# A change to a kernel

A Trainium2 kernel in Tile. Each change is traced through the code before it is run; then its result is given, and at the end why.

## The inputs

From the reference program:

~~~python
D_MODEL = 1024
BATCH = 1
SEQ = 256
DEPTH = 1
DEC_BATCH = 1
DEC_SEQ = 2048
PAST_LEN = 128
HY_WIDTH = 512
N_ATTN_HEADS = 8
HEAD_DIM = 64
ATTN_WIDTH = N_ATTN_HEADS * HEAD_DIM
MIX_WIDTH = HY_WIDTH + ATTN_WIDTH
HY_ORDER = 2
HY_DIRS = 2
HY_EMB = 33
HY_BANDS = (HY_EMB - 1) // 2
HY_FILTER_HIDDEN = 64
HY_DECAY_SLOW = 3.07
HY_DECAY_FAST = 15.35
DILATED_BRANCHES = ((128, 1), (512, 4), (2048, 16))
ATTN_BLOCK = 64
D_FF = 2816
NORM_EPS = 1e-6
NEG_INF = -1e30
kernel_name = 'hybrid_hyena_dilated_alibi_encoder'
~~~

The reference program's inputs, by name, type and shape:

~~~text
x_prompt: float32 [1, 256, 1024]
x_sample: float32 [1, 2048, 1024]
c_prompt: float32 [1, 1024]
c_sample: float32 [1, 1024]
ada_w: float32 [1, 1024, 6144]
ada_b: float32 [1, 6144]
norm1_g: float32 [1, 1024]
w_in: float32 [1, 1024, 3072]
hy_short_w: float32 [1, 3, 1536]
hy_short_b: float32 [1, 1536]
hy_pos_w1: float32 [1, 33, 64]
hy_pos_b1: float32 [1, 64]
hy_sin_freq: float32 [1, 2, 64]
hy_pos_w2: float32 [1, 64, 64]
hy_pos_b2: float32 [1, 64]
hy_pos_w3: float32 [1, 64, 2048]
hy_decay: float32 [1, 2, 2, 512]
hy_skip: float32 [1, 2, 512]
hy_out_g: float32 [1, 512]
attn_out_g: float32 [1, 512]
w_out: float32 [1, 1024, 1024]
norm2_g: float32 [1, 1024]
ffn_w_gate: float32 [1, 1024, 2816]
ffn_w_up: float32 [1, 1024, 2816]
ffn_conv_w: float32 [1, 3, 2816]
ffn_conv_b: float32 [1, 2816]
ffn_w_down: float32 [1, 2816, 1024]
final_g: float32 [1024]
~~~

## The kernel

This version passes the check below. Parts that the changes do not touch are left out, as marked.

~~~python
import math
from contextlib import ExitStack
import numpy as np
import concourse.bass as bass
import concourse.tile as tile
from concourse import mybir
from concourse.masks import make_identity
from concourse._compat import with_exitstack
F32 = mybir.dt.float32
F32R = mybir.dt.float32r
AF = mybir.ActivationFunctionType
ALU = mybir.AluOpType
AX = mybir.AxisListType
PSUM = bass.MemoryType.PSUM
DRAM = bass.MemoryType.DRAM
P = 128
D = 1024
NT = 2304
LP, LS = 256, 2048
C = 512
NF = 22
EPS = 1e-6
REQ = ((0, LP), (LP, LS))
DILS = (1, 4, 16)
def _round12(x):
    x = np.ascontiguousarray(x, dtype=np.float32)
    b = x.view(np.uint32).astype(np.uint64)
    b = (b + 0x7FF + ((b >> 12) & 1)) & 0xFFFFF000
    return b.astype(np.uint32).view(np.float32)
def _hilo(x):
    x = np.asarray(x, dtype=np.float32)
    hi = _round12(x)
    return np.stack([hi, _round12(x - hi)])
def _dft(L):
    N = 2 * L
# ... lines 36 to 81 left out
def _feat(L):
    f = np.float32
    t = np.arange(L, dtype=f)
    tn = t / f(max(L - 1, 1))
    nb = 16
    step = np.arange(nb - 1, dtype=f) / f(nb - 1)
    bands = np.concatenate([f(1e-4) * (f(1) - step) + f(15) * step, np.array([15], f)]).astype(f)
    ang = (f(2.0 * math.pi / L) * t[:, None]) * bands[None, :]
    return np.concatenate([tn[:, None], np.cos(ang), np.sin(ang)], axis=-1).astype(f)
def _features():
    def order(L):
        nh = L // 128
        return _feat(L).reshape(64, 2, nh, 33).transpose(2, 1, 0, 3).reshape(L, 33)
    fp, fs = order(LP), order(LS)
    halves = [np.concatenate([fp[h * 128:(h + 1) * 128], fs[h * 1024:(h + 1) * 1024]]) for h in range(2)]
    return np.ascontiguousarray(np.transpose(np.stack(halves), (2, 0, 1)))
def _slopes():
    return np.array([2.0 ** (-(h + 1)) for h in range(8)], np.float32)
def _attn_bias():
    s = _slopes()[:, None, None]
    def mk(rel, ok, dil):
        b = s * (np.abs(rel) * dil).astype(np.float32)[None]
        return np.where(ok[None], b, np.float32(1e30)).astype(np.float32)
# ... lines 105 to 116 left out
    def cols(v):
        return np.ascontiguousarray(v.reshape(-1, P).T)
# ... lines 119 to 151 left out
    for r, (_, L) in enumerate(REQ):
# ... lines 153 to 155 left out
class Hybrid:
    def __init__(self, tc, a, y):
        self.tc, self.nc, self.a, self.y = tc, tc.nc, a, y
    def pool(self, st, name, bufs=1, space=None, side=None):
        kw = {} if space is None else {"space": space}
        if space is not DRAM:
            kw["reuse_waits"] = "tile"
        if side is not None:
            kw["side"] = side
        return st.enter_context(self.tc.tile_pool(name=name, bufs=bufs, **kw))
    def sub(self, eng, lo, x, hi):
        eng.tensor_tensor(out=lo, in0=x, in1=hi.bitcast(F32), op=ALU.subtract)
    def mm3(self, out, wh, wl, xh, xl, first, last):
        mm = self.nc.tensor.matmul
        mm(out, wh, xh, start=first, stop=False)
        mm(out, wh, xl, start=False, stop=False)
        mm(out, wl, xh, start=False, stop=last)
    def setup(self, st):
# ... lines 174 to 176 left out
        self.ident = cp.tile([P, P], F32, name="ident")
        make_identity(nc, self.ident)
        self.ones = cp.tile([P, P], F32, name="ones")
        nc.vector.memset(self.ones, 1.0)
        self.eps = cp.tile([P, 1], F32, name="eps")
        nc.vector.memset(self.eps, EPS)
        def ld(name, shape):
            t = cp.tile(shape, F32, name="c_" + name)
            nc.sync.dma_start(out=t, in_=a[name])
            return t
# ... lines 187 to 192 left out
        self.mod = cp.tile([P, 6, 8, 2], F32, name="mod")
        self.ga = cp.tile([P, 2, 8, 2], F32, name="ga")
        d = self.dr
        self.tok = {k: d.tile([NT, C], F32, name="d_" + k) for k in ("hv", "x1", "x2", "av", "hy")}
        self.qT = d.tile([C, NT], F32, name="d_qT")
        self.kT = d.tile([C, NT], F32, name="d_kT")
        self.Od = [d.tile([NT, 4, 132], F32, name=f"d_O{b}") for b in range(3)]
        self.rnc = [[d.tile([1, C], F32, name=f"d_rnc{r}{o}") for o in range(2)] for r in range(2)]
        self.x1T = d.tile([P, 8, 2, NT // 2], F32, name="d_x1T")
        self.opT = d.tile([P, 7, 4, NT // 2], F32, name="d_opT")
    def weave(self, streams, until=None):
        live = [x for x in streams if x[0] is not None]
        while live:
            x = min(live, key=lambda y: (y[2] + 0.5) / y[1])
            x[2] += 1
            try:
                next(x[0])
            except StopIteration:
                g, x[0] = x[0], None
                live.remove(x)
                if until is not None and g is until:
                    return
    def ada_finish(self, s):
        nc = self.nc
        md = self.mod[:, s]
        nc.vector.tensor_tensor(out=md, in0=md, in1=self.ada_b[:, 8 * s:8 * s + 8].unsqueeze(2).broadcast_to([P, 8, 2]),
                                op=ALU.add)
        if s in (1, 4):
            g = self.gains[:, s // 4]
            nc.vector.scalar_tensor_tensor(out=self.ga[:, s // 4], in0=md, scalar=1.0,
                                           in1=g.unsqueeze(2).broadcast_to([P, 8, 2]), op0=ALU.add, op1=ALU.mult)
    def ada_tensor(self, pool, psp):
        nc = self.nc
        ps = [psp.tile([P, 512], F32, tag=t, name="adaps", bufs=2) for t in ("ps", "ps", "pf")]
        for j in range(8):
            raw = pool.tile([P, 1536], F32, tag="ada", name="ada", bufs=4)
# ... lines 229 to 232 left out
        row = pool.tile([2, 1536], F32, tag="adar", name="adar", bufs=1)
        for c in range(3):
            nc.scalar.copy(row[:, 512 * c:512 * c + 512], ps[c][0:2])
        pt = psp.tile([P, 512], F32, tag="pf", name="adat", bufs=2)
# ... lines 237 to 241 left out
    def ada_rows(self, pool):
        nc = self.nc
        t = pool.tile([P, 2, 1024], F32, name="crows")
        nc.scalar.dma_start(out=t, in_=self.a["c_rows"].rearrange("r n -> (r n)").partition_broadcast(P))
        nc.scalar.activation(t, t, AF.Silu)
        return t
    def ada_vector(self, s, pool, rows, bufs, ms=range(8)):
        nc = self.nc
        for m in ms:
            raw = pool.tile([P, 1024], F32, tag="adat", name="adat", bufs=bufs)
            nc.sync.dma_start(out=raw, in_=self.a["ada_t"][s, m])
            junk = pool.tile([P, 1024], F32, tag="adaj", name="adaj", bufs=1)
            for r in range(2):
                nc.vector.tensor_tensor_reduce(out=junk, in0=raw, in1=rows[:, r], scale=1.0, scalar=0.0, op0=ALU.mult,
                                               op1=ALU.add, accum_out=self.mod[:, s, m, r:r + 1])
            yield
    def sin_layer(self, wp, ps, n, b, sf, out, tagp):
        nc = self.nc
        v = nc.vector
        u = wp.tile([P, 384], F32, tag="su", name=tagp + "u", bufs=2)[:, :n]
        k = wp.tile([P, 384], F32, tag="sk", name=tagp + "k", bufs=2)[:, :n]
# ... lines 263 to 274 left out
    def filters(self, psp):
        nc, a = self.nc, self.a
        self.fA = [[self.dr.tile([P, L // 64, C], F32, name=f"d_fA{r}{o}") for o in range(2)]
                   for r, (_, L) in enumerate(REQ)]
        with ExitStack() as st:
            hp = self.pool(st, "f_h", side="left")
            Hh = hp.tile([P, NT], F32R, name="Hh")
            Hl = hp.tile([P, NT], F32R, name="Hl")
            with ExitStack() as s2:
                wp = self.pool(s2, "f_mlp", side="left")
                w1 = wp.tile([33, 64], F32, name="w1")
                w2 = wp.tile([P, 64], F32, name="w2")
                pb = wp.tile([P, 4], F32, name="pb")
                ft = wp.tile([33, 2, 1152], F32, name="ft")
# ... lines 289 to 292 left out
                for q in range(3):
                    cs = slice(384 * q, 384 * q + 384)
                    h1, h2 = (wp.tile([P, 384], F32, tag=t, name=t, bufs=2) for t in ("h1", "h2"))
                    hh, hl = (wp.tile([P, 384], F32R, tag=t, name=t, bufs=2) for t in ("hh", "hl"))
                    ps = psp.tile([P, 512], F32, tag="pf", name="mlp1", bufs=2)
# ... lines 298 to 300 left out
                    ps = psp.tile([P, 512], F32, tag="pf", name="mlp2", bufs=2)
# ... lines 302 to 305 left out
                    nc.scalar.copy(hh, h2)
                    self.sub(nc.vector, hl, h2, hh)
                    for src, dst in ((hh, Hh), (hl, Hl)):
                        s = src.bitcast(F32)
# ... lines 310 to 324 left out
            for r in range(2):
                f1.append(cp.tile([P, 2, 2, P], F32R, name=f"fkt{r}"))
                nc.gpsimd.dma_start(out=f1[r], in_=a[f"f1_{r}"][:, 1:3])
                tn.append(cp.tile([P, REQ[r][1] // 128], F32, name=f"tn{r}"))
                nc.sync.dma_start(out=tn[r], in_=a[f"tn_{r}"])
            for o in range(2):
                ab = fp.tile([P, 1024], F32, tag="absd", name="absd")
                w3s = fp.tile([P, 1024], F32R, tag="W3s", name="W3s")
                oc = slice(1024 * o, 1024 * o + 1024)
                nc.sync.dma_start(out=ab, in_=a["decay"][oc].partition_broadcast(P))
                for d in range(2):
                    w3 = fp.tile([P, C], F32, tag="w3", name="w3")
# ... lines 337 to 340 left out
                    nc.scalar.copy(w3s[:, dc], w3)
                    self.sub(nc.vector, w3s[64:128, dc], w3[64:128], w3s[64:128, dc])
                nc.scalar.activation(ab, ab, AF.Abs)
                for r in (1, 0):
# ... lines 345 to 347 left out
    def filter_unit(self, r, o, cp, wp, psp, hsl, w3s, ab, f1, tn):
# ... lines 349 to 352 left out
        A = self.fA[r][o]
        def step1(n2, F):
            hi = wp.tile([P, C], F32R, tag="fhi", name="fhi", bufs=3)
            lo = wp.tile([P, C], F32R, tag="flo", name="flo", bufs=3)
            nc.scalar.copy(hi, F)
            self.sub(nc.gpsimd, lo, F, hi)
            ps = psp.tile([P, 512], F32, tag="pf", name="fs1", bufs=2)
            w = f1[:, 1 if n2 == 0 else 0]
            self.mm3(ps, w[:, 0], w[:, 1], hi, lo, True, True)
            ae = wp.tile([P, C], F32, tag="fae", name="fae", bufs=3)
            nc.scalar.copy(ae, ps)
            nc.sync.dma_start(out=A[:, n2, :], in_=ae)
        acc = cp.tile([P, C], F32, tag="acc", name="acc", bufs=2)
        nc.gpsimd.memset(acc, 0.0)
        def halves(q, F):
            for d in range(2):
                E = wp.tile([P, C], F32, tag="fE", name="fE", bufs=2)
                cs = slice(d * C, (d + 1) * C)
                nc.scalar.activation(E, ab[:, cs], AF.Exp, scale=tn[:, q:q + 1])
                ps = psp.tile([P, 512], F32, tag="ps", name="fw3")
# ... lines 373 to 381 left out
        for grp in sched:
            F = {}
            for q in grp:
                for h in range(2):
                    n2 = q + h * nh
                    F[n2] = wp.tile([P, C], F32, tag="fF", name=f"F{n2}", bufs=6)
# ... lines 388 to 390 left out
            for n2, t in F.items():
                t2 = wp.tile([P, C], F32, tag="fabs", name="fabs", bufs=2)
                nc.scalar.activation(t2, t, AF.Abs)
                nc.gpsimd.tensor_tensor(out=acc, in0=acc, in1=t2, op=ALU.add)
            if grp == (0,):
                ps = psp.tile([P, 512], F32, tag="pf", name="fnr", bufs=2)
                nc.tensor.matmul(ps[0:1, :], self.ones[:, 0:1], acc, start=True, stop=True)
                nr = wp.tile([1, C], F32, tag="fnr", name="fnr", bufs=1)
# ... lines 399 to 401 left out
                rn = wp.tile([1, C], F32, tag="fnr", name="frn", bufs=1)
# ... lines 403 to 407 left out
    PASS = (
# ... lines 409 to 412 left out
    RW = 386
    OWN = ((0, 768), (768, 1536), (1536, 2304))
    def segs(self, c0, n):
        out = []
        for r, (off, L) in enumerate(REQ):
            s, e = max(c0, off), min(c0 + n, off + L)
            if s < e:
                out.append((r, s - c0, e - c0))
        return out
    def x_tile(self, wp, c0, n, j):
        x = wp.tile([P, 2, self.RW], F32, tag="x", name="x", bufs=self.XB)[:, :, :n]
        self.nc.sync.dma_start(out=x, in_=self.a["xT"][:, j:j + 2, c0:c0 + n])
        return x
    def x_rstd(self, psp, acc, c0, n):
        nc = self.nc
        rs = self.rs[:, c0:c0 + n]
        ps = psp.tile([P, 512], F32, tag="pt", name="rsps", bufs=2)[:, :n]
        for k in range(2):
            nc.tensor.matmul(ps, self.ones, acc[:, k], start=(k == 0), stop=(k == 1))
        nc.scalar.activation(rs, ps, AF.Sqrt, scale=1.0 / D, bias=self.eps)
        nc.vector.reciprocal(rs, rs)
    def input_rstd(self, wp, w2, psp, p):
        nc = self.nc
        c0, c1 = sum(self.PASS[p - 1][1]), sum(self.PASS[p][1])
        for s0, s1 in ((c0, (c0 + c1) // 2), ((c0 + c1) // 2, c1)):
            n = s1 - s0
            acc = w2.tile([P, 2, self.RW], F32, tag="rsacc", name="rsacc", bufs=1)[:, :, :n]
            for j in range(0, 8, 2):
# ... lines 441 to 443 left out
                else:
                    nc.scalar.activation(x, x, AF.Square)
                    nc.gpsimd.tensor_tensor(out=acc, in0=acc, in1=x, op=ALU.add)
            self.x_rstd(psp, acc, s0, n)
            yield
    def normed(self, x, c0, n):
        self.nc.vector.tensor_tensor(out=x, in0=x, in1=self.rs[:, c0:c0 + n].unsqueeze(1).broadcast_to([P, 2, n]),
                                     op=ALU.mult)
    def first_input(self, wp, w2, psp):
        nc = self.nc
        X = []
        for i, (c0, n) in enumerate(self.PASS[0]):
            acc = w2.tile([P, 2, self.RW], F32, tag="rsacc", name="rsacc", bufs=1)[:, :, :n]
            for j in range(0, 8, 2):
# ... lines 458 to 461 left out
                else:
                    sq = wp.tile([P, 772], F32, tag="u", name="sq", bufs=2).rearrange("p (k n) -> p k n", k=2)[:, :, :n]
# ... lines 464 to 469 left out
    def modulate(self, X, both=False):
        nc = self.nc
        for i, j, c0, n, x in X:
            for k in range(2):
                for r, s, e in self.segs(c0, n):
                    xs = x[:, k, s:e]
                    ga, sh = self.ga[:, 0, j + k, r:r + 1], self.mod[:, 0, j + k, r:r + 1]
                    if both and k:
                        nc.vector.tensor_scalar(out=xs, in0=xs, scalar1=ga, scalar2=sh, op0=ALU.mult, op1=ALU.add)
                    else:
                        nc.scalar.activation(xs, xs, AF.Identity, scale=ga, bias=sh)
        return X
    def modulated(self, wp, p):
        X = []
        for i, (c0, n) in enumerate(self.PASS[p]):
            for j in range(0, 8, 2):
                x = self.x_tile(wp, c0, n, j)
                self.normed(x, c0, n)
                X.append((i, j, c0, n, x))
        return self.modulate(X)
    def split(self, hp, X, H):
        nc = self.nc
        for i, j, _, n, x in X:
            hi = hp.tile([P, 2, self.RW], F32R, tag=f"hh{i}{j}", name="hThi")[:, :, :n]
            lo = hp.tile([P, 2, self.RW], F32R, tag=f"hl{i}{j}", name="hTlo")[:, :, :n]
            nc.scalar.copy(hi, x)
            self.sub(nc.vector, lo, x, hi)
            H[i] += [(hi[:, k], lo[:, k]) for k in range(2)]
    XB = 8
    def load_w(self, wp, src, k, tag, n=8, raws=3, bufs=2):
        nc = self.nc
        raw = wp.tile([P, 8, P], F32, tag="wraw", name=tag + "raw", bufs=raws)[:, :n]
        nc.sync.dma_start(out=raw, in_=src)
        hi = wp.tile([P, 8, P], F32R, tag="whi", name=tag + "hi", bufs=bufs)[:, :n]
        lo = wp.tile([P, 8, P], F32R, tag="wlo", name=tag + "lo", bufs=bufs)[:, :n]
        nc.scalar.copy(hi, raw)
        self.sub(nc.vector, lo, raw, hi)
        return hi, lo
    def project(self, hp, wp, w2, psp, ms, H=None):
        nc, a = self.nc, self.a
        pending = []
        def flush():
            while pending:
                pending.pop(0)()
        def to_tokens(src, dst, o0, o1, k):
            def go():
                for t0 in range(0, 6, 3):
                    ps = psp.tile([P, 512], F32, tag="pt", name="pjt", bufs=2)
                    for t in range(3):
                        nc.tensor.transpose(ps[:, t * P:(t + 1) * P], src[:, (t0 + t) * P:(t0 + t + 1) * P],
                                            self.ident)
                    if t0 == 0:
                        tt = wp.tile([P, 6, P], F32, tag="tt", name="tt", bufs=2)
                    nc.vector.tensor_copy(tt[:, t0:t0 + 3], ps[:, :3 * P].rearrange("p (t c) -> p t c", c=P))
                nc.sync.dma_start(out=dst[o0:o1].rearrange("(t p) c -> p t c", p=P)[:, :, k * P:(k + 1) * P], in_=tt)
            return go
        for p in range(3):
            if p == 0 and H is None:
                X = self.modulated(wp, 0)
            if p or H is None:
                H = [[], []]
                self.split(hp, X, H)
            yield
            o0, o1 = self.OWN[p]
            base = self.PASS[p][0][0]
            for m in ms:
                wh, wl = self.load_w(wp, a["w_in"][m], m, "wi", raws=2)
                u = wp.tile([P, 772], F32, tag="u", name="u", bufs=2)
                for (c0, n), hs in zip(self.PASS[p], H):
                    ps = psp.tile([P, 512], F32, tag="ps", name="pj")
# ... lines 540 to 557 left out
                yield
                if p < 2 and m == ms[2] and w2 is not None:
                    yield from self.input_rstd(wp, w2, psp, p + 1)
                if p < 2 and m == ms[5]:
                    X = self.modulated(wp, p + 1)
        flush()
    def short_conv(self, wp, u, base, o0, o1, m):
        nc = self.nc
        c = wp.tile([P, 768], F32, tag="cv", name="cv", bufs=2)
        for r, (off, L) in enumerate(REQ):
# ... lines 568 to 570 left out
            w = self.short[:, m]
            nc.gpsimd.tensor_scalar(out=c[:, s - o0:e - o0], in0=u[:, s - base:e - base], scalar1=w[:, 1:2],
                                    scalar2=w[:, 3:4], op0=ALU.mult, op1=ALU.add)
            s2 = max(s, off + 1)
# ... lines 575 to 580 left out
    def time_major(self, t, r, q):
        off, L = REQ[r]
        nh = L // 128
        v = t[off:off + L].rearrange("(i h n) c -> h i n c", h=2, n=nh)
        return [v[h, :, q:q + 2] for h in range(2)]
    def ring(self, wp, name, dt=F32):
        return wp.tile([P, 2, C], dt, tag="hr", name=name, bufs=self.HR)
    HR = 4
    def hyena_first(self, wp, psp, r, An, n, z):
        nc = self.nc
        f1 = self.hc[r][0]
        for k in range(2):
            S = self.ring(wp, "hS", F32R)
            for h in range(2):
                own, oth = slice(64 * h, 64 * h + 64), slice(64 - 64 * h, 128 - 64 * h)
                nc.scalar.copy(S[own, h], z[own, k])
                self.sub(nc.vector, S[oth, h], z[own, k], S[own, h])
            ae = self.ring(wp, "hae")
            for h in range(2):
                ps = psp.tile([P, C], F32, tag="hpt", name="hs1", bufs=1)
# ... lines 601 to 605 left out
    def hyena_second(self, wp, psp, r, o, A, B):
        nc = self.nc
        n2c = REQ[r][1] // 64
        rnc = wp.tile([P, C], F32, tag="hrn", name="hrn", bufs=1)
# ... lines 610 to 616 left out
        for g in range(n2c + 1):
            cur = None
            if g < n2c:
                i = g % 2
                if i == 0:
                    gs = slice(g, g + 2)
                    tab = wp.tile([P, 2, 2, P], F32, tag="htab", name="htab", bufs=2)
# ... lines 624 to 626 left out
                    xk = wp.tile([P, 2, C], F32, tag="hk", name="hk", bufs=1)
                    nc.sync.dma_start(out=xk, in_=Kg[:, gs])
                ps = psp.tile([P, C], F32, tag="hps", name="hs2k")
                nc.tensor.matmul(ps, tab[:, i, 0], xk[:, i], start=True, stop=True)
                K = wp.tile([P, C], F32, tag="hK", name="hK", bufs=2)
                nc.vector.tensor_tensor(out=K, in0=ps, in1=rnc, op=ALU.mult)
                ps = psp.tile([P, C], F32, tag="hps", name="hs2z")
                nc.tensor.matmul(ps, tab[:, i, 0], xz[:, i], start=True, stop=True)
                t1 = wp.tile([P, C], F32, tag="ht1", name="ht1", bufs=3)
                t2 = wp.tile([P, C], F32, tag="ht2", name="ht2", bufs=1)
# ... lines 637 to 640 left out
                v.tensor_tensor(out=t2[up], in0=ps[up], in1=K[lo_], op=ALU.mult)
                nc.gpsimd.tensor_tensor(out=t1, in0=t1, in1=t2, op=ALU.add)
                cur = (g, tab, t1)
                yield
            if prev is not None:
                g2, tb, pp = prev
                ps = psp.tile([P, C], F32, tag="hpt", name="hs3", bufs=1)
# ... lines 648 to 655 left out
    def hyena(self, wp, psp, r):
# ... lines 657 to 660 left out
        A = [self.dr.tile([P, n2c, C], F32, name=f"d_hA{r}{o}") for o in range(2)]
        B = [self.dr.tile([n2c * P, C], F32, name=f"d_hB{r}{o}") for o in range(2)]
        An = [x.rearrange("m (h n) c -> n m h c", h=2) for x in A]
        def rows_in(t, q0, name):
            z = wp.tile([P, 2, C], F32, tag="hz", name=name, bufs=2)
            for h, rows in enumerate(self.time_major(t, r, q0)):
                nc.sync.dma_start(out=z[64 * h:64 * h + 64], in_=rows)
            return z
        for q0 in range(0, nh, 2):
            yield from self.hyena_first(wp, psp, r, An[0], q0, rows_in(self.tok["hv"], q0, "hz"))
        for o in range(2):
            yield from self.hyena_second(wp, psp, r, o, A[o], B[o])
            Bm = B[o].rearrange("(m h n) c -> n m h c", h=2, n=nh)
            for q0 in range(0, nh, 2):
                x = rows_in(self.tok["x2" if o else "x1"], q0, "hg")
                for k in range(2):
                    D = self.ring(wp, "hD")
                    nc.sync.dma_start(out=D, in_=Bm[q0 + k])
                    ps = psp.tile([P, C], F32, tag="hpt", name="hs4", bufs=1)
# ... lines 680 to 688 left out
    def hyena_consts(self, cp):
        nc, a = self.nc, self.a
        self.hc = []
        for r in range(2):
            f1 = cp.tile([P, 2, P], F32R, name=f"hf1{r}")
            nc.gpsimd.dma_start(out=f1, in_=a[f"f1_{r}"][:, 0])
            gi = cp.tile([P, 64], F32, name=f"hgi{r}")
            nc.sync.dma_start(out=gi, in_=a[f"gi_{r}"])
            self.hc.append((f1, gi))
# ... lines 698 to 712 left out
    def attention_values(self, wp, b, cs):
        nc = self.nc
        dil = DILS[b]
        vt = wp.tile([P, 22, P], F32, tag="aV", name="aV", bufs=2)
# ... lines 717 to 745 left out
    def attention(self, wp, psS, psT, psO):
        nc, a = self.nc, self.a
        q1, q2 = [], []
        def scores(heads, g, i, blk, ot, bias, b):
            r, kind, _ = g
            res, j, nb = blk
            dil = DILS[b]
            off, L = REQ[r]
            ps = psS.tile([P, 2, 256], F32, tag="aS", name="aS")
            sb = wp.tile([P, 2, 256], F32, tag="aP", name="aP", bufs=2)
            for hh in range(2):
                Qh, Ql, Ks = heads[hh]
                t0 = off + res + dil * P * j
                qs = slice(t0, t0 + dil * (P - 1) + 1, dil)
                if kind == "win":
                    qa, qb = Qh[:, qs], Ql[:, qs]
                    k0 = max(0, P * j - 64)
                    n = min(nb * P, P * j + 192) - k0
                    v0, N = 0, n
                    b0 = k0 - (P * j - 64)
                    m0 = off + res + dil * k0
                    rhs = Ks[:, m0:m0 + dil * (n - 1) + 1:dil]
                elif kind == "res":
                    qa, qb = Qh[:, qs], Ql[:, qs]
                    e = res - res % 2
                    rhs = Ks[:, off:off + L].rearrange("p (j s) -> p s j", s=dil)[:, e:e + 2]
                    v0, n, N, b0 = P * (res % 2), P, 256, 0
                else:
                    qa, qb = Qh[:, off + j:off + L:2], Ql[:, off + j:off + L:2]
                    rhs = Ks[:, off:off + L].rearrange("p (j s) -> p s j", s=2)
                    v0, n, N, b0 = P * j, P, 256, 256 if b == 1 else 128
                nc.tensor.matmul(ps[:, hh, :N], qa, rhs, start=True, stop=False)
                nc.tensor.matmul(ps[:, hh, :N], qb, rhs, start=False, stop=True)
            for hh in range(2):
                mn, dn = ot[:, i, 128 + hh:129 + hh], ot[:, i, 130 + hh:131 + hh]
                nc.vector.tensor_tensor_reduce(out=sb[:, hh, :n], in0=ps[:, hh, v0:v0 + n],
                                               in1=bias[:, hh, b0:b0 + n], scale=1.0, scalar=3e38,
                                               op0=ALU.add, op1=ALU.min, accum_out=mn)
                nc.scalar.activation(sb[:, hh, :n], sb[:, hh, :n], AF.Exp, scale=-1.0, bias=mn, accum_out=dn)
            return sb, n
        def flip(x):
            sb, n, first = x["sb"], x["n"], x["first"]
            ch = [(0, 64), (64, 128)] if first else [(0, P)] + ([(P, n - P)] if n > P else [])
            pt = psT.tile([P, 2, 2, P], F32, tag="aT", name="aT")
# ... lines 790 to 792 left out
            pe = wp.tile([P, 2, 2, P], F32, tag="aPT", name="aPT", bufs=3)
# ... lines 794 to 800 left out
        def values(x):
            po, vt, i, pe, ch = x["po"], x["vt"], x["i"], x["pe"], x["ch"]
            for hh in range(2):
                hs = slice(64 * hh, 64 * hh + 64)
                for c, (c0, cn) in enumerate(ch):
                    nc.tensor.matmul(po[:, i, hs], pe[:cn, hh, c], vt[:cn, x["v"] + c * x["vs"], hs],
                                     start=(c == 0), stop=(c == len(ch) - 1))
            if x["last"]:
                ot, n = x["ot"], x["i"] + 1
                nc.vector.tensor_copy(ot[:, :n, 0:P], po[:, :n])
                x["store"]()
        def store(b, hp, g, ot):
            r, kind, blks = g
            dil = DILS[b]
            off, L = REQ[r]
            O = self.Od[b][off:off + L, hp]
            res, j, nb = blks[0]
            def go():
                if kind == "win":
                    rows = O.rearrange("(j p s) k -> s p j k", p=P, s=dil)[res]
                    nc.sync.dma_start(out=rows[:, j:j + len(blks)], in_=ot[:, :len(blks)])
                elif kind == "res":
                    rows = O.rearrange("(p s) k -> p s k", s=dil)
                    nc.sync.dma_start(out=rows[:, res:res + len(blks)], in_=ot[:, :len(blks)])
                else:
                    nc.sync.dma_start(out=O.rearrange("(p s) k -> p s k", s=2), in_=ot[:, :len(blks)])
            return go
        def prepare(hp, out):
            out += [[wp.tile([P, NT], F32R, tag=t, name=t, bufs=4) for t in ("Qh", "Ql", "Ks")] for _ in range(2)]
            up = slice(64, 128)
            for c0 in range(0, NT, 576):
                cc = slice(c0, c0 + 576)
                for hh, (Qh, Ql, Ks) in enumerate(out):
                    hr = slice(64 * (2 * hp + hh), 64 * (2 * hp + hh) + 64)
                    for t, src in ((Ql, self.qT), (Ks, self.kT)):
                        for d in range(2):
                            nc.sync.dma_start(out=t[64 * d:64 * d + 64, cc].bitcast(F32), in_=src[hr, cc])
                    nc.scalar.copy(Qh[:, cc], Ql[:, cc].bitcast(F32))
                    self.sub(nc.vector, Ql[:, cc], Ql[:, cc].bitcast(F32), Qh[:, cc])
                    kh = wp.tile([P, 576], F32R, tag="kh", name="kh", bufs=1)
                    nc.scalar.copy(kh[up], Ks[up, cc].bitcast(F32))
                    self.sub(nc.gpsimd, Ks[up, cc], Ks[up, cc].bitcast(F32), kh[up])
                    nc.vector.tensor_copy(Ks[0:64, cc], Ks[0:64, cc].bitcast(F32))
                    yield
        k = 0
        nxt = []
        for _ in prepare(0, nxt):
            pass
        for hp in range(4):
            cs = slice(hp * P, hp * P + P)
            heads, nxt = nxt, []
            ahead = prepare(hp + 1, nxt) if hp < 3 else iter(())
            yield
            for b in range(3):
# ... lines 855 to 857 left out
                bias = wp.tile([P, 2, 384], F32, tag="aB", name="aB", bufs=2)
                nc.sync.dma_start(out=bias[:, :, :w], in_=a["abias"][:, 2 * hp:2 * hp + 2, lo:lo + w])
                vt, vbase = self.attention_values(wp, b, cs)
                for g in self.attention_groups(b):
                    r, kind, blks = g
                    ot = wp.tile([P, 4, 132], F32, tag="aO", name="aO", bufs=3)
                    po = psO.tile([P, 4, P], F32, tag="aOp", name="aOp")
                    for i, blk in enumerate(blks):
                        res, j, nb = blk
                        sb, n = scores(heads, g, i, blk, ot, bias, b)
                        x = dict(sb=sb, n=n, first=(kind == "win" and j == 0), k=k, po=po, vt=vt, i=i, ot=ot,
                                 last=(i == len(blks) - 1), store=store(b, hp, g, ot))
                        if kind == "win":
                            x["v"], x["vs"] = vbase[r] + j * dil + res, dil
# ... lines 872 to 874 left out
                        if k % 6 == 0:
                            next(ahead, None)
                        yield
                        q1.append(x)
# ... lines 879 to 885 left out
            for _ in ahead:
                pass
        for y in q1:
            flip(y)
# ... lines 890 to 892 left out
    RATES = dict(p1=42, f=90, ad=36, h1=110, p2=39, h2=180, at=440)
    def mixers(self):
        R = self.RATES
        proj, first, atn, left, hy = (ExitStack() for _ in range(5))
        ps = self.pool(proj, "p_ps", bufs=2, space=PSUM, side="right")
        psF = self.pool(left, "f_ps", bufs=2, space=PSUM, side="left")
        hp = self.pool(proj, "p_h", side="right")
        wp = self.pool(proj, "p_w", side="right")
        w2 = self.pool(first, "p_w2", side="right")
        self.rs = hp.tile([P, NT], F32, name="rs")
        f = self.filters(psF)
        with ExitStack() as st:
            ap = self.pool(st, "ada1", side="right")
            rows = self.ada_rows(ap)
            X = self.first_input(wp, w2, ps)
            self.weave([[self.ada_tensor(ap, psF), 8, 0], [self.ada_vector(0, ap, rows, 3, range(4, 8)), 4, 0]])
            self.ada_finish(0)
        H = [[], []]
        for i in range(0, 8, 4):
            self.split(hp, self.modulate(X[i:i + 4], True), H)
        g = self.project(hp, wp, w2, ps, range(0, 12), H)
        for x in (g, f, f, f):
            next(x)
        self.weave([[f, R["f"], 0], [g, R["p1"], 0]])
        left.close()
# ... lines 918 to 922 left out
        def units():
            for r in range(2):
                yield from self.hyena(wh, psH, r)
        h = [units(), R["h1"], 0]
        with ExitStack() as st:
            ap = self.pool(st, "ada2", side="left")
            def rest():
                rows = self.ada_rows(ap)
                for i in (2, 3, 4, 5):
                    yield from self.ada_vector(i, ap, rows, 1)
                    self.ada_finish(i)
            g = self.project(hp, wp, None, ps, range(12, 24))
            self.weave([h, [rest(), R["ad"], 0], [g, R["p2"], 0]], until=g)
        proj.close()
# ... lines 937 to 943 left out
    def merged(self, wp, psp, mg, c0):
        nc = self.nc
        v = nc.vector
        mh = wp.tile([P, 8, 256], F32R, tag="omh", name="omh", bufs=2)
        ml = wp.tile([P, 8, 256], F32R, tag="oml", name="oml", bufs=2)
        ss = wp.tile([P, 4], F32, tag="oss", name="oss", bufs=2)
        tiles = []
        for i in range(2):
            rows = slice(c0 + i * P, c0 + (i + 1) * P)
            O = wp.tile([P, 3, 4, 132], F32, tag="oO", name="oO", bufs=2)
            for b in range(3):
                nc.sync.dma_start(out=O[:, b], in_=self.Od[b][rows])
            hy = wp.tile([P, C], F32, tag="ohy", name="ohy", bufs=2)
            nc.sync.dma_start(out=hy, in_=self.tok["hy"][rows])
            s = wp.tile([P, 3, 4, 2], F32, tag="os", name="os", bufs=2)
            g = wp.tile([P, 4, 2], F32, tag="og", name="og", bufs=2)
# ... lines 960 to 969 left out
            at = wp.tile([P, C], F32, tag="oat", name="oat", bufs=2)
            av = at.rearrange("p (h k e) -> p h k e", h=4, k=2)
            for b in range(3):
# ... lines 973 to 976 left out
                if b:
                    nc.gpsimd.tensor_tensor(out=av, in0=av, in1=ob, op=ALU.add)
            junk = O[:, 0, :, 0:128]
            nc.scalar.activation(junk, hy.rearrange("p (h e) -> p h e", h=4), AF.Square, accum_out=ss[:, 2 * i:2 * i + 1])
            nc.scalar.activation(junk, at.rearrange("p (h e) -> p h e", h=4), AF.Square, accum_out=ss[:, 2 * i + 1:2 * i + 2])
            tiles.append((hy, at))
        rs = wp.tile([P, 4], F32, tag="ors", name="ors", bufs=2)
        nc.scalar.activation(rs, ss, AF.Sqrt, scale=1.0 / C, bias=self.eps)
        v.reciprocal(rs, rs)
        for i, pair in enumerate(tiles):
            for k, t in enumerate(pair):
                v.scalar_tensor_tensor(out=t, in0=t, scalar=rs[:, 2 * i + k:2 * i + k + 1],
                                       in1=mg[:, k * C:(k + 1) * C], op0=ALU.mult, op1=ALU.mult)
                ps = psp.tile([P, 512], F32, tag="pt", name="ot", bufs=2)
# ... lines 991 to 994 left out
                nc.scalar.copy(mh[:, dst[0], dst[1]], pv)
                self.sub(v, ml[:, dst[0], dst[1]], pv, mh[:, dst[0], dst[1]])
        return mh, ml
    def output(self, psp, ap):
        nc, a = self.nc, self.a
        last = None
        with ExitStack() as st:
            cp = self.pool(st, "o_c", side="left")
            wp = self.pool(st, "o_w", side="left")
            mg = cp.tile([P, 1024], F32, name="mg")
            nc.sync.dma_start(out=mg, in_=a["mixg"].partition_broadcast(P))
            nxt = self.merged(wp, psp, mg, 0)
            W = []
            for m in range(8):
                raw = wp.tile([P, 8, 256], F32, tag="ox", name="oraw", bufs=2)[:, :, :P]
                nc.sync.dma_start(out=raw, in_=a["w_out"][m])
                hi = cp.tile([P, 8, P], F32R, name=f"owh{m}")
                lo = cp.tile([P, 8, P], F32R, name=f"owl{m}")
                nc.scalar.copy(hi, raw)
                self.sub(nc.vector, lo, raw, hi)
                W.append((hi, lo))
            for c0 in range(0, NT, 256):
                r = 0 if c0 < LP else 1
                mh, ml = nxt
                xT = wp.tile([P, 8, 256], F32, tag="ox", name="ox", bufs=2)
                xe = xT.rearrange("p m (e t) -> p m e t", e=2)
                nc.sync.dma_start(out=xe, in_=a["xD"][:, :, :, c0 // 2:c0 // 2 + P])
                if c0 + 256 < NT:
                    nxt = self.merged(wp, psp, mg, c0 + 256)
                for m in range(8):
                    ps = psp.tile([P, 512], F32, tag="ps", name="om")
# ... lines 1026 to 1029 left out
                    sq = (ap if m == 0 else wp).tile([P, 256], F32, tag="osq", name="osq", bufs=2)
# ... lines 1031 to 1033 left out
                    else:
                        nc.gpsimd.tensor_tensor(out=acc, in0=acc, in1=sq, op=ALU.add)
                    if m == 3 and last is not None:
                        px, pacc, pc, pr = last
                        rs = wp.tile([P, 256], F32, tag="ors2", name="ors2", bufs=1)
                        self.rstd(psp.tile([P, 512], F32, tag="pr", name="rstd", bufs=1), [pacc], rs)
# ... lines 1040 to 1044 left out
    def ffn_block(self, vp, xT, rs, c0, r, js):
# ... lines 1046 to 1049 left out
        V = vp.tile([P, 2, 2, n, P], F32, tag="fV", name="fV", bufs=1)
        T = vp.tile([P, 4, n, P], F32, tag="fT", name="fT", bufs=1)
# ... lines 1052 to 1060 left out
        to = self.opT[:, :, js[0]:js[0] + n, c0 // 2:c0 // 2 + P]
# ... lines 1062 to 1064 left out
    def rstd(self, ps, parts, rs):
        nc = self.nc
        ps = ps[:, :rs.shape[1]]
        for i, x in enumerate(parts):
            nc.tensor.matmul(ps, self.ones, x, start=(i == 0), stop=(i == len(parts) - 1))
        nc.scalar.activation(rs, ps, AF.Sqrt, scale=1.0 / D, bias=self.eps)
        nc.vector.reciprocal(rs, rs)
    B11, T1, T2, T4, T3, B21, B22 = range(7)
    HB = 578
    FB = ((0, 0), (1152, 1148))
    CH = ((0, 290), (290, 578))
    def output_ffn(self):
        with ExitStack() as top, ExitStack() as s:
# ... lines 1078 to 1080 left out
            H = {}
            with ExitStack() as s2:
                g = self.output(self.pool(s2, "psO", bufs=5, space=PSUM), h1)
                for _ in range(45):
                    next(g)
                ahead = self.operands(H, 0, early)
                for _ in g:
                    next(ahead, None)
            h2 = self.pool(top, "n_h2", side="right")
            for x in "hl":
# ... lines 1091 to 1095 left out
            self.Gd = self.dr.tile([P, NF // 2, 7, NT // 2], F32, name="d_G")
            self.Sd = {i: self.dr.tile([P, 4, NF // 2, P], F32, name=f"d_S{i}") for i in range(7)}
            for b in range(2):
                if b:
                    H = {}
                for _ in self.operands(H, b, range(7) if b else range(2, 7)):
                    pass
                T0, W0 = [], []
                self.gate_up(b, psp, gp, wp, H, self.down_first(wp, T0, W0) if b else None)
            self.down(psp, T0, W0, s.close)
    def operand(self, x, i, j):
        return self.hpool[x, i].tile([P, self.HB], F32R, tag=f"h{x}{i}{j}", name=f"h{x}{i}")
    def operands(self, H, b, which):
        c0 = self.FB[b][1] // 2
        for i in which:
            for j in range(4):
                hi, lo = self.operand("h", i, j), self.operand("l", i, j)
                x = lo.bitcast(F32)
                self.nc.sync.dma_start(out=x, in_=self.opT[:, i, j, c0:c0 + self.HB])
                self.nc.scalar.copy(hi, x)
                self.sub(self.nc.gpsimd if i % 2 else self.nc.vector, lo, x, hi)
                H[i, j] = (hi, lo)
                yield
    def weights7(self, wp, src):
        nc = self.nc
        v = nc.vector
        raw = wp.tile([P, 2, 2, 4, P], F32, tag="wraw", name="wraw", bufs=2)
        nc.sync.dma_start(out=raw, in_=src)
        A11, A12, A21, A22 = raw[:, 0, 0], raw[:, 0, 1], raw[:, 1, 0], raw[:, 1, 1]
        def parts(x, eng):
            hi = wp.tile([P, 4, P], F32R, tag="whi", name="whi", bufs=3)
            lo = wp.tile([P, 4, P], F32R, tag="wlo", name="wlo", bufs=3)
            nc.scalar.copy(hi, x)
            self.sub(eng, lo, x, hi)
            return hi, lo
        def combine(x, y, op):
            s = wp.tile([P, 4, P], F32, tag="ws", name="ws", bufs=4)
            v.tensor_tensor(out=s, in0=x, in1=y, op=op)
            return s
        yield parts(A11, v)
        s1 = combine(A21, A22, ALU.add)
        s2 = combine(s1, A11, ALU.subtract)
        yield parts(s1, nc.gpsimd)
        s4 = combine(A12, s2, ALU.subtract)
        yield parts(s2, v)
        yield parts(A22, v)
        s3 = combine(A11, A21, ALU.subtract)
        yield parts(s3, nc.gpsimd)
        yield parts(A12, v)
        yield parts(s4, v)
    def product(self, wp, psp, src, H, emit, ahead=None):
        nc = self.nc
        v, g = nc.vector, nc.gpsimd
        kept = {}
        for i, (wh, wl) in enumerate(self.weights7(wp, src)):
            for c, (s, e) in enumerate(self.CH):
                n = e - s
                ps = psp.tile([P, 512], F32, tag="ps", name=f"w{i}")[:, :n]
                for j in range(4):
                    self.mm3(ps, wh[:, j], wl[:, j], H[i, j][0][:, s:e], H[i, j][1][:, s:e], j == 0, j == 3)
                k = wp.tile([P, 290], F32, tag=f"k{i}", name=f"k{i}", bufs=2)[:, :n] if i in (0, 1, 2, 4) else None
# ... lines 1157 to 1171 left out
            if ahead is not None:
                next(ahead, None)
    def gate_up(self, b, psp, gp, wp, H, ahead):
        nc, a = self.nc, self.a
        N = 2 * self.HB
        t0, c0 = self.FB[b]
        own = t0 - c0
        for q in range(NF // 2):
            gs = [gp.tile([P, N], F32, tag=f"gs{k}", name="gs", bufs=1) for k in range(2)]
            cv = [gp.tile([P, 1152], F32, tag=f"cv{k}", name="cv", bufs=1) for k in range(2)]
            def gate(eng, k, h, s, n, x, y):
                out = gs[k].rearrange("p (t e) -> p e t", e=2)[:, h, s:s + n]
                eng.tensor_tensor(out=out, in0=x, in1=y, op=ALU.add)
            def up(eng, k, h, s, n, x, y):
                u = wp.tile([P, 290], F32, tag="us", name="us", bufs=3)[:, :n]
                eng.tensor_tensor(out=u, in0=x, in1=y, op=ALU.add)
                o = own // 2
                s1, e1 = max(s, o), min(s + n, o + 576)
                nc.gpsimd.tensor_tensor(out=G[k][:, h, s1 - o:e1 - o], in0=u[:, s1 - s:e1 - s],
                                        in1=cv[k].rearrange("p (t e) -> p e t", e=2)[:, h, s1 - o:e1 - o], op=ALU.mult)
            self.product(wp, psp, a["w_gate"][q], H, gate)
            if b == 0 and q == 0:
                acc, c1, r1 = self.last
                rs = gp.tile([P, 256], F32, tag="fr", name="fr", bufs=1)
                self.rstd(psp.tile([P, 512], F32, tag="ps", name="rstd"), [acc], rs)
                for j in range(4):
                    xT = gp.tile([P, 2, 1, 256], F32, tag="fx", name="fx", bufs=1)
# ... lines 1199 to 1202 left out
            for k in range(2):
                w = self.fconv[:, 2 * q + k]
                nc.gpsimd.tensor_scalar(out=cv[k], in0=gs[k][:, own:own + 1152], scalar1=w[:, 1:2], scalar2=w[:, 3:4],
                                        op0=ALU.mult, op1=ALU.add)
                for r, s, e in self.segs(t0, 1152):
                    off, L = REQ[r]
                    s2 = max(s, off + 1 - t0)
                    e2 = min(e, off + L - 1 - t0)
                    nc.vector.scalar_tensor_tensor(out=cv[k][:, s2:e], in0=gs[k][:, own + s2 - 1:own + e - 1],
                                                   scalar=w[:, 0:1], in1=cv[k][:, s2:e], op0=ALU.mult, op1=ALU.add)
                    nc.vector.scalar_tensor_tensor(out=cv[k][:, s:e2], in0=gs[k][:, own + s + 1:own + e2 + 1],
                                                   scalar=w[:, 2:3], in1=cv[k][:, s:e2], op0=ALU.mult, op1=ALU.add)
                nc.scalar.activation(cv[k], cv[k], AF.Gelu_apprx_tanh)
            G = [x[:, :1152].rearrange("p (e t) -> p e t", e=2) for x in gs]
            self.product(wp, psp, a["w_up"][q], H, up, ahead if q == NF // 2 - 1 else None)
            T = [x.rearrange("p (e t) -> p e t", e=2) for x in cv]
# ... lines 1219 to 1222 left out
            to = self.Gd[:, q, :, t0 // 2:t0 // 2 + 576]
            dma = (nc.gpsimd if b and q == NF // 2 - 1 else nc.sync).dma_start
            dma(out=to[:, self.B11], in_=G[0][:, 0])
            dma(out=to[:, self.B21:], in_=G[1])
# ... lines 1227 to 1231 left out
    def down_sums(self, wp, n):
# ... lines 1233 to 1235 left out
        raw = wp.tile([P, 2, 2, 4, P], F32, tag="wraw", name="sraw", bufs=2)[:, :, :, :q1 - q0]
# ... lines 1237 to 1239 left out
        S = {}
        for i, x in ((self.B11, A11), (self.B21, A12), (self.T4, A22)):
            nc.sync.dma_start(out=self.Sd[i][:, mp, q0:q1], in_=x)
        for i, x, y, op in ((1, A21, A22, ALU.add), (2, 1, A11, ALU.subtract), (6, A12, 2, ALU.subtract),
                            (4, A11, A21, ALU.subtract)):
            S[i] = wp.tile([P, 4, P], F32, tag="ws", name="sw", bufs=4)[:, :q1 - q0]
# ... lines 1246 to 1248 left out
    def down_chunk(self, b, i, q):
        hi, lo = (self.operand(x, *divmod(self.ring_at, 4))[:, :576] for x in "hl")
        self.ring_at = (self.ring_at + 1) % 26
        x = lo.bitcast(F32)
        self.nc.sync.dma_start(out=x, in_=self.Gd[:, q, i, 576 * b:576 * b + 576])
        self.nc.scalar.copy(hi, x)
        self.sub(self.nc.gpsimd if q % 3 == 2 else self.nc.vector, lo, x, hi)
        return hi, lo
    def down_first(self, wp, T, W):
        nc = self.nc
        self.ring_at = 0
        NQ = NF // 2
# ... lines 1261 to 1266 left out
        raw = wp.tile([P, 2, 2, 4, P], F32, tag="wraw", name="draw", bufs=2).rearrange("p r k q m -> p (r k q) m")[:, :NQ]
# ... lines 1268 to 1270 left out
        for q0 in range(0, NQ, 4):
            k = min(4, NQ - q0)
            hi, lo = (wp.tile([P, 4, P], F32R, tag="w" + x, name="dw" + x, bufs=3)[:, :k] for x in ("hi", "lo"))
            nc.scalar.copy(hi, raw[:, q0:q0 + k])
            self.sub(nc.vector, lo, raw[:, q0:q0 + k], hi)
            W += [(hi[:, q], lo[:, q]) for q in range(k)]
    def down(self, psp, T0, W0, close):
# ... lines 1278 to 1280 left out
        def matmuls(T, W, cs):
            pss = [(c, psp.tile([P, 512], F32, tag="ps", name="fd")[:, :hn]) for c in cs]
            for c, ps in pss:
                cc = slice(hn * c, hn * c + hn)
                for q, (xh, xl) in enumerate(T):
                    self.mm3(ps, *W[q], xh[:, cc], xl[:, cc], q == 0, q == NQ - 1)
            return pss
        pss = matmuls(T0, W0, (0, 1))
        close()
        with ExitStack() as st:
            dp = self.pool(st, "d_w", side="left")
            def weights(i, mp):
                lo = dp.tile([P, NQ, P], F32R, tag="dwl", name="dwl", bufs=3)
# ... lines 1294 to 1296 left out
                hi = dp.tile([P, NQ, P], F32R, tag="dwh", name="dwh", bufs=3)
# ... lines 1298 to 1300 left out
                for q0 in (0, 4, 8):
                    q1 = min(NQ, q0 + 4)
                    self.sub(v, lo[:, q0:q1], x[:, q0:q1], hi[:, q0:q1])
                return [(hi[:, q], lo[:, q]) for q in range(NQ)]
            def out(q, mp):
                return dp.tile([P, n], F32, tag=f"o{q}{mp}", name="o" + q, bufs=1)
            def add(o, pss, x):
                for c, ps in pss:
                    cc = slice(hn * c, hn * c + hn)
                    v.tensor_tensor(out=o[:, cc], in0=ps, in1=x[:, cc], op=ALU.add)
            def residual(b, m, e, x, cs, new):
                c0, c1 = hn * cs[0], hn * cs[-1] + hn
                x1 = dp.tile([P, n], F32, tag="x1", name="x1", bufs=2)
# ... lines 1314 to 1331 left out
            def finish(b, e, c, acc, kept):
                cc = slice(hn * c, hn * c + hn)
                rs = dp.tile([P, hn], F32, tag="rs", name="rs3", bufs=1)
                self.rstd(psp.tile([P, 512], F32, tag="ps", name="rstd"), [x[:, cc] for x in acc], rs)
# ... lines 1336 to 1344 left out
            def result(b, i, mp, pss):
# ... lines 1346 to 1361 left out
                elif i == self.T4:
                    X = out("X", mp)
# ... lines 1364 to 1379 left out
            W = {1: weights(self.B11, 1)}
            T = {0: T0}
# ... lines 1382 to 1398 left out
def hybrid_layer_kernel(ctx: ExitStack, tc: tile.TileContext, a, y):
    k = Hybrid(tc, a, y)
    k.setup(ctx)
    k.mixers()
    k.output_ffn()
def kernel(**inputs):
# ... lines 1405 to 1409 left out
    for name, v in lay.items():
        arrays[f"in_{name}"] = v
        a[name] = nc.dram_tensor(f"in_{name}", v.shape, mybir.dt.from_np(v.dtype), kind="ExternalInput").ap()
    y = nc.dram_tensor("out_y", (P, 8, 2, NT // 2), F32, kind="ExternalOutput").ap()
# ... lines 1414 to 1419 left out
~~~

## The check

Each version is built for the chip and then run in the instruction-level simulator with its race detector on. The run must end, and the outputs must be finite and agree with the reference within bounds. A version can fail by a data race, a semaphore race, a deadlock, NaN or inf, wrong values, a read of memory that it has not written, or a refusal by the build. The simulator fills memory that was never written with NaN and refuses most reads of bytes that still belong to an earlier tile. Tile gives a tile its slot at its first write; tiles of one tag take their slots in the order in which the code first writes them, while other ready work may be reordered; a deadlock over slots is found when the kernel is built. The race detector takes semaphore waits and drains, with what follows from them, as order. Queue order serves between TensorE's matmuls and transposes, except in the row-tile case below; on another engine it does not order a compute instruction's write after an earlier compute instruction's read, whatever the distance. It also counts as data races, when nothing orders them, two engines on one PSUM bank and 32-partition quadrant, reads included; two matmuls from different row tiles of one tiling mode into one bank and quadrant; and two Pool instructions in which different Q7 cores both read or both write the same 16 partitions, the cores being counted from each operand's start partition. A wait on an engine's compute instruction covers its earlier compute instructions. Most reads of SBUF or PSUM bytes last written under another tensor's name are refused, padding included.

## Change 1, to the kernel above

~~~diff
--- before.py
+++ after.py
@@ -594,7 +594,7 @@
             for h in range(2):
                 own, oth = slice(64 * h, 64 * h + 64), slice(64 - 64 * h, 128 - 64 * h)
                 nc.scalar.copy(S[own, h], z[own, k])
-                self.sub(nc.vector, S[oth, h], z[own, k], S[own, h])
+                self.sub(nc.gpsimd, S[oth, h], z[own, k], S[own, h])
             ae = self.ring(wp, "hae")
             for h in range(2):
                 ps = psp.tile([P, C], F32, tag="hpt", name="hs1", bufs=1)
@@ -844,8 +844,8 @@
                     yield
         k = 0
         nxt = []
-        for _ in prepare(0, nxt):
-            pass
+        own = prepare(0, nxt)
+        next(own)
         for hp in range(4):
             cs = slice(hp * P, hp * P + P)
             heads, nxt = nxt, []
@@ -864,6 +864,8 @@
                     po = psO.tile([P, 4, P], F32, tag="aOp", name="aOp")
                     for i, blk in enumerate(blks):
                         res, j, nb = blk
+                        if hp == 0 and k % 4 == 1:
+                            next(own, None)
                         sb, n = scores(heads, g, i, blk, ot, bias, b)
                         x = dict(sb=sb, n=n, first=(kind == "win" and j == 0), k=k, po=po, vt=vt, i=i, ot=ot,
                                  last=(i == len(blks) - 1), store=store(b, hp, g, ot))
~~~

### Trace

1. The diff, hunk by hunk.
- Hunk 1, `hyena_first`: the subtract that writes `S[oth, h]` from `z[own, k]` and `S[own, h]` moves from VectorE to GpSimd. It touches tags "hr" and "hz", SBUF only, on 64-partition operands.
- Hunk 2, `attention`: `prepare(0, nxt)` is no longer run to its end before the head loop. One `next(own)` runs. It touches the tiles "Qh", "Ql", "Ks" ([128, 2304], bufs=4) and "kh".
- Hunk 3, block loop: for `hp == 0`, one more step of `own` is traced whenever `k % 4 == 1`, just before `scores`.

2. Hunk 1, operands. For h=0, `own` is 0:64 and `oth` is 64:128. For h=1 they swap. `z` comes from `wp.tile` and `S` from `self.ring`, so no PSUM operand reaches GpSimd. A float32r output on GpSimd already appears in `self.sub(nc.gpsimd, lo, F, hi)`. The new feature is the shift of 64 partitions between inputs and output. The Trainium skill, "GPSIMD Engine Reference", states that core k works on partitions 16k to 16k+15 for ordinary compute. It does not say whether the build refuses an output that starts on another partition. That question stays open.

3. Hunk 1, neighbours on the Pool queue. Could different cores touch the same 16 partitions? With cores counted from each operand's start, the h=1 read of `z[64:128, k]` assigns partition 64 to core 0. The h=0 instruction reads `z[0:64, k]`, a disjoint range. Its write `S[64:128, 0]` and the h=1 read `S[64:128, 1]` are different columns, and both start at 64, so the core mapping is the same. A reused "hr" slot is guarded by the tile's reuse waits. No race follows from the printed lines.

4. Hunk 2, what `prepare` writes per step. The first line, `out += [...]`, creates all six tiles, so `heads` has two entries after one `next`. The loops are `c0` in 0, 576, 1152, 1728 and `hh` in 0, 1, with `yield` inside the `hh` loop, giving 8 steps.
- Step 1: head 0, columns 0:576.
- Step 2: head 1, columns 0:576.
- Steps 3 and 4: columns 576:1152.
- Step 8: head 1, columns 1728:2304.
After `next(own)` only step 1 is traced. `heads[1]` has no writer yet for `Qh`, `Ql` or `Ks`.

5. The first block. `k = 0` is set before the loop. The increment of `k` lies in lines left out of `attention`. It is not among the printed lines between the loop head and `scores`, so the first block runs with k=0. Then `k % 4 == 1` is false and `own` does not advance. `scores` runs `for hh in range(2): Qh, Ql, Ks = heads[hh]` and issues `nc.tensor.matmul(ps[:, hh, :N], qa, rhs, start=True, stop=False)`. For hh=1, `qa` is a slice of head 1's `Qh` and `rhs` is a slice of head 1's `Ks`.

6. Does anything write those tiles first? The only writers are the `dma_start` lines, `nc.scalar.copy(Qh[:, cc], ...)` and the subtracts in `prepare` step 2. These are traced at k=1, after the k=0 matmuls. Tile orders by trace order, so a write traced later does not feed an earlier read. The line `if k % 6 == 0: next(ahead, None)` comes after `scores` and advances `prepare(1, ...)`, which writes other tiles. The group order is in `attention_groups`, which is left out, but every kind of block reads `heads[1]`. So the k=0, hh=1 matmul reads tiles that nothing has written, on every schedule.

7. Later trips. `own` advances at k = 1, 5, 9, 13, 17, 21, 25. Columns 576:1152 are complete at k=9, and columns 1728:2304 at k=25. With dil=1 a "win" block j of request 1 reads keys up to column 256 + 128j + 191. For j=2 that is 703, and for j=15 the window is capped at column 2303. Branch 0 has about 2 + 16 = 18 blocks, so blocks near k=17 would read columns written only at k=21 and k=25. These faults come after the one in step 6.

8. Slots. "Qh", "Ql" and "Ks" have 4 slots each, and hp=0 and hp=1 together hold 4 tiles per tag. "kh" (bufs=1) is written and consumed inside each step. No slot cycle appears while hp=0 runs. A tile whose first access is a read has no write traced before that read to take its slot, and the Trainium skill does not say how the builder treats that.

9. Weighing. The read of head 1's unwritten `Qh` and `Ks` at k=0 is certain and ranks first. A build refusal, either of the partition-shifted GpSimd subtract or of a tile read before any write, is possible and would come earlier, but no printed line shows it. A Pool race found no support. The forecast is a failure by a read of memory that was never written or still holds an earlier tile's bytes.

Verdict before the run: it reads memory that it has not written, or goes out of bounds (chance of passing: 2 in 100).

### Result

The version read memory that it had not written, or went out of bounds.

~~~text
RuntimeError: Attempt to read data for sbuf tensor Qh_9081 (id: 1407) accessed memory that's potentially conflicting with
  - rsacc_2982 (line 439, id: 562)
~~~

## Trying a fix

Step 6 found this: `Qh_9081` is read at columns never written, likely head 1's in the first block, so its bytes still belong to `rsacc_2982`, whose tile line is 439, in `input_rstd`. Step 7 names the later column shortfalls; the same repair must cover them.

~~~diff
--- before.py
+++ after.py
@@ -847,4 +847,5 @@
         own = prepare(0, nxt)
         next(own)
+        next(own)
         for hp in range(4):
             cs = slice(hp * P, hp * P + P)
@@ -865,5 +866,5 @@
                     for i, blk in enumerate(blks):
                         res, j, nb = blk
-                        if hp == 0 and k % 4 == 1:
+                        if hp == 0:
                             next(own, None)
                         sb, n = scores(heads, g, i, blk, ot, bias, b)
~~~

Two steps write columns 0:576 of both heads; one step per block completes 1152 at the second block and 2304 at the sixth. Request 1 needs columns past 576 from j=2, past 1152 from j=6 and past 1728 from j=11, so ascending windows fit with either request first. The left-out order in `attention_groups` is the main risk; the shifted GpSimd subtract is a smaller one. No slot is added. Chance of passing: 86 in 100.

The patched version passed the check.

The run confirms the two changed lines together; neither was tested alone, and the patched version was not run on a chip. It cures the fault: the writes are now traced ahead of the reads. It gives up part of the spread, as the last preparation step comes at the sixth block. The ascending window order was assumed from the left-out `attention_groups`; the pass does not show it. The GpSimd subtract stayed, untested alone.

## Why change 1 failed

The rule comes from the check: most reads of bytes last written under another tensor's name are refused, these matmuls' here among them, so a tile's write has to be traced before such a read.

In the original kernel `for _ in prepare(0, nxt): pass` traced all 8 steps before any block, and that protected every column of both heads.

A chip would be harmed: by the code, the matmul would take stale bytes as queries and keys.

The trace in hindsight. Steps 5 and 6 decided it, by the right cause. Step 6 is false in "The only writers are": `nc.vector.tensor_copy(Ks[0:64, cc], ...)` also writes `Ks`. It lies in the same `prepare` step, so the finding holds.

Steps 5 and 7 rested on the left-out increment of `k`, step 7 also on the left-out group order. Step 7's second fault, late columns, did not appear in the patched version, which advances at each block of the first head pair until the steps run out.

The result bears on step 8: the build went through, so if the read was head 1's, it accepted a read before any write. The patched version keeps the partition-shifted GpSimd subtract, so steps 2 and 3 close for the build and the simulator, though not for the chip.

To carry over. When a generator that fills tiles is interleaved with the loop that reads them, count its yields against the trips. Check that every head and column range a block reads has its write traced before that read.
